# A change to a kernel

A Trainium2 kernel in raw Bass for eight cores. Each change is traced through the code before it is run; then its result is given, and at the end why.

## The inputs

From the reference program:

~~~python
D_MODEL = 1024
BATCH = 8
SEQ = 4096
DEPTH = 1
CHUNK = 64
Q_BLOCK = 128
N_MEM = 256
HEAD_DIM = 64
A_HEADS = 4
A_QK_DIM = HEAD_DIM
A_V_DIM = 2 * HEAD_DIM
B_HEADS = 8
B_DIM = HEAD_DIM
B_LEFT_CHUNKS = 8
B_BAND = B_LEFT_CHUNKS + 1
REL_CLIP = 128
C_HEADS = 4
C_DIM = 128
D_FF = 2816
ROPE_THETA = 10000.0
EPS = 1e-6
NEG = -1e30
N_BRANCH = 3
A_Q = A_HEADS * 2 * A_QK_DIM
A_V = A_HEADS * A_V_DIM
B_W = B_HEADS * B_DIM
C_W = C_HEADS * C_DIM
BRANCH_W = 512
IN_COLS = 2 * A_Q + A_V + 3 * B_W + C_W
def setup_inputs(seed: int = 0) -> dict:
    key = jax.random.key(seed)
    ks = iter(jax.random.split(key, 40))
    L, D, F = DEPTH, D_MODEL, D_FF
    def w(shape, fan_in):
        return jax.random.normal(next(ks), shape, jnp.float32) * (fan_in ** -0.5)
    def gain(shape):
        return 1.0 + 0.01 * jax.random.normal(next(ks), shape, jnp.float32)
    def small(shape, s):
        return s * jax.random.normal(next(ks), shape, jnp.float32)
    return {
        "x": jax.random.normal(next(ks), (BATCH, SEQ, D), jnp.float32),
        "mem": jax.random.normal(next(ks), (BATCH, N_MEM, D), jnp.float32),
        "ffn1_norm": gain((L, D)),
        "ffn1_wg": w((L, D, F), D),
        "ffn1_wu": w((L, D, F), D),
        "ffn1_wd": w((L, F, D), F),
        "mix_norm": gain((L, D)),
        "w_in": w((L, D, IN_COLS), D),
        "a_q_norm": gain((L, A_QK_DIM)),
        "a_k_norm": gain((L, A_QK_DIM)),
        "a_lambda": small((L, 4, A_QK_DIM), 0.1),
        "a_sub_norm": gain((L, A_V_DIM)),
        "b_q_norm": gain((L, B_DIM)),
        "b_k_norm": gain((L, B_DIM)),
        "b_rel_bias": small((L, B_HEADS, 2 * REL_CLIP + 1), 0.1),
        "mem_norm": gain((L, D)),
        "w_mem_kv": w((L, D, 2 * C_W), D),
        "c_q_norm": gain((L, C_DIM)),
        "c_k_norm": gain((L, C_DIM)),
        "w_gate": w((L, D, N_BRANCH * D), D),
        "b_gate": small((L, N_BRANCH * D), 0.01),
        "w_branch": w((L, N_BRANCH, BRANCH_W, D), BRANCH_W),
        "w_out": w((L, D, D), D),
        "ffn2_norm": gain((L, D)),
        "ffn2_wg": w((L, D, F), D),
        "ffn2_wu": w((L, D, F), D),
        "ffn2_wd": w((L, F, D), F),
        "final_norm": gain((L, D)),
    }
~~~

## The kernel

This version passes the check below. Parts that the changes do not touch are left out, as marked.

~~~python
import math
from contextlib import ExitStack
import numpy as np
import concourse.bass as bass
import concourse.mybir as mybir
from concourse.bass_utils import run_bass_kernel_spmd
F32 = mybir.dt.float32
BF16 = mybir.dt.bfloat16
AF = mybir.ActivationFunctionType
ALU = mybir.AluOpType
AX = mybir.AxisListType.X
D = 1024
SEQ = 4096
NMEM = 256
DFF = 2816
NFC = DFF // 128
T = 512
EPS = 1e-6
NSLOT = 4
SLOTW = 4096
LA = 6
LAMBDA_INIT = 0.8 - 0.6 * math.exp(-0.3 * 0)
PV_FFN1, PV_MIX, PV_FFN2, PV_FIN, PV_MEMN = 0, 8, 16, 24, 32
PV_BG = 40
PV_AQ, PV_AK, PV_ASUB, PV_BQ, PV_BK, PV_CQ, PV_CK = 64, 65, 66, 67, 68, 69, 70
PV_SUBROW = 72
PV_LAM = 200
AVW = 130
NPV = PV_LAM + 256
CM_INV1024, CM_BD64, CM_C128, CM_ONES, CM_IDENT, CM_ROT, CM_MASKA, CM_ONESL, CM_ONESR, CM_SEL0, CM_SEL1 = range(11)
NCM = 11
NEG = -30000.0
SM_NEGLAM, SM_GSUB, SM_EPS, SM_ONE = 0, 1, 2, 8
CSCALE = 128.0 ** -0.5
def _fm(w, c0, cw=128):
    k = w.shape[0]
    nk = k // 128
    return np.ascontiguousarray(
        w[:, c0:c0 + cw].reshape(nk, 128, cw).transpose(1, 0, 2).reshape(128, nk * cw))
def build_units():
    units = []
    units.append(("mk", 4096))
    units.append(("mv", 4096))
    for f in (1, 2):
        for i in range(11):
            units.append((f"ffn{f}_up{i}", 4096))
        for dc in range(8):
            units.append((f"ffn{f}_dn{dc}", NFC * 128))
        if f == 1:
            for nm in ("ak", "av", "aq", "bk", "bv", "bq", "cq"):
# ... lines 51 to 63 left out
UNITS, UOFF, WALLW = build_units()
# ... lines 65 to 104 left out
    def colmajor(v):
        return v.reshape(8, 128).T
# ... lines 107 to 161 left out
    def then_inc(self, sem, value=1):
        return self
    def wait_ge(self, sem, value):
        return self
    def matmul(self, *a, **k):
        return self
    def activation(self, *a, **k):
        return self
    def copy(self, *a, **k):
        return self
    def mul(self, *a, **k):
        return self
    def tensor_tensor(self, *a, **k):
        return self
    def scalar_tensor_tensor(self, *a, **k):
        return self
    def tensor_scalar(self, *a, **k):
        return self
    def tensor_copy(self, *a, **k):
        return self
    def reciprocal(self, *a, **k):
        return self
    def reduce_sum(self, *a, **k):
        return self
    def memset(self, *a, **k):
        return self
    def dma_start(self, *a, **k):
        return self
class Waits:
    def __init__(self, e):
        self.e = e
        self.seen = {}
    def wait_ge(self, name, sem, value):
        if value > self.seen.get(name, 0):
            self.seen[name] = value
            self.e.wait_ge(sem, value)
class Values:
    def __init__(self):
        self.sem = {}
        self.names = []
        self.value = {}
        self.bank = {}
        self.dry = True
        self.restart()
    def restart(self):
        self.count = {}
        self.tenants = [0] * 8
    def _sem(self, name):
        if self.dry and name not in self.names:
            self.names.append(name)
        return self.sem.get(name)
    def sig(self, name, *key):
        n = self.count[name] = self.count.get(name, 0) + 1
        assert self.dry or self.value[(name, *key)] == n
        self.value[(name, *key)] = n
        return self._sem(name), 1
    def dsig(self, name, *key):
        n = self.count[name] = self.count.get(name, 0) + 16
        assert self.dry or self.value[(name, *key)] == n
        self.value[(name, *key)] = n
        return self._sem(name), 16
    def at(self, name, *key):
        return name, self._sem(name), (self.value.get((name, *key), 1) if self.dry else self.value[(name, *key)])
    def vacant(self, key, bank):
        n = self.tenants[bank]
        assert self.dry or self.bank[key] == (bank, n)
        self.bank[key] = (bank, n)
        self.tenants[bank] += 1
        return f"free{bank}", self._sem(f"free{bank}"), n
    def filled(self, key):
        return self.sig(f"full{self.bank[key][0]}", key)
    def full(self, key):
        return self.at(f"full{self.bank[key][0]}", key)
    def release(self, key):
        return self._sem(f"free{self.bank[key][0]}"), 1
    def released(self, key):
        b, n = self.bank.get(key, (0, 0))
        return f"free{b}", self._sem(f"free{b}"), n + 1
class Rotation:
    def __init__(self, banks):
        self.n = 0
        self.over(banks)
    def over(self, banks):
        self.banks = list(banks)
        return self
    def take(self):
        b = self.banks[self.n % len(self.banks)]
        self.n += 1
        return b
JOBS = [(nm, i) for nm in ("ak", "av", "aq", "bk", "bv", "bq", "cq") for i in range(4)]
ROPED = ("ak", "aq")
TOKEN_MAJOR = ("av", "bv")
FM = [i for i, (nm, _) in enumerate(JOBS) if nm not in TOKEN_MAJOR]
RP = [i for i, (nm, _) in enumerate(JOBS) if nm in ROPED]
JOB = {j: i for i, j in enumerate(JOBS)}
JOB_CM = {"ak": CM_BD64, "aq": CM_BD64, "bk": CM_BD64, "bq": CM_BD64, "cq": CM_C128}
JOB_PV = {"ak": PV_AK, "aq": PV_AQ, "bk": PV_BK, "bq": PV_BQ, "cq": PV_CQ}
def build_program(S=SEQ, debug=False):
    NT = S // T
    NKB = S // 128
    nc = bass.Bass("TRN2", target_bir_lowering=False)
    xT = nc.dram_tensor("xT", [D, S], F32, kind="ExternalInput").ap()
    memT = nc.dram_tensor("memT", [D, NMEM], F32, kind="ExternalInput").ap()
    wall = nc.dram_tensor("wall", [128, WALLW], F32, kind="ExternalInput").ap()
    pvec_d = nc.dram_tensor("pvec", [128, NPV], F32, kind="ExternalInput").ap()
    cmat_d = nc.dram_tensor("cmat", [128, NCM * 128], F32, kind="ExternalInput").ap()
    cos_d = nc.dram_tensor("cosT", [128, S], F32, kind="ExternalInput").ap()
    sin_d = nc.dram_tensor("sinT", [128, S], F32, kind="ExternalInput").ap()
    btab_d = nc.dram_tensor("btab", [128, 8, 640], F32, kind="ExternalInput").ap()
    outT = nc.dram_tensor("outT", [D, S], F32, kind="ExternalOutput").ap()
    scr = nc.dram_tensor("scr", [128, WALLW], BF16, kind="Internal").ap()
    es = ExitStack()
    def sb(name, shape, dt):
        return es.enter_context(nc.sbuf_tensor(name, shape, dt))
    akT = sb("akT", [128, 4, S], BF16)
    avc = sb("avc", [128, NKB, 4, AVW], BF16)
    bkT = sb("bkT", [128, 4, 1024], BF16)
    bvc = sb("bvc", [128, 8, 512], BF16)
    x_sb = sb("x_sb", [128, 8, T], F32)
    hT = sb("hT", [128, 8, T], BF16)
    U = sb("U", [128, 24, T], BF16)
    wring = sb("wring", [128, NSLOT, SLOTW], BF16)
    cos_sb = sb("cos_sb", [128, T], F32)
    sin_sb = sb("sin_sb", [128, T], F32)
    BT = sb("BT", [128, 8, 640], BF16)
    mkT = sb("mkT", [128, 4, NMEM], BF16)
    mvc = sb("mvc", [128, 2, 512], BF16)
    cm = sb("cm", [128, NCM, 128], BF16)
    pv = sb("pv", [128, NPV], F32)
    sm = sb("sm", [128, 16], F32)
    smb = sb("smb", [128, 24], F32)
    asm = sb("asm", [128, 16], F32)
    sqh = sb("sqh", [128, 2, T], BF16)
    ftmp = sb("ftmp", [128, 6, T], F32)
    etmp = sb("etmp", [128, 6, T], BF16)
    qn = sb("qn", [128, 2, T], BF16)
    ps = [es.enter_context(nc.psum_tensor(f"psb{i}", [128, 512], F32)) for i in range(8)]
    def hid(fc):
        return U[:, fc, :]
    def C(i, m=128):
        return cm[:, i, 0:m]
    def aqT(h):
        return U[:, h, :]
    def bqT(c):
        return U[:, 4 + c, :]
    def cqT(h):
        return U[:, 8 + h, :]
    def oT(n, k):
        return U[:, 12 + 4 * n + k, :]
    def yT(k):
        return U[:, k, :]
    Uf = U[:, 8:24, :].bitcast(F32).rearrange("p (k a) c -> p k (a c)", a=2)
    xflat = x_sb[:, :, :].rearrange("p a b -> p (a b)")
    rn = ftmp[:, 5, :]
    eps_ap = sm[:, SM_EPS:SM_EPS + 1]
    oraw = ftmp[:, 0:3, :].rearrange("p a b -> p (a b)")[:, 0:1032].rearrange("p (a c) -> p a c", c=129)
    odiff = ftmp[:, 5, :].rearrange("p (a c) -> p a c", c=128)
    osqr = oraw[:, 0:4, 0:128]
    onorm = sqh[:, 0, :].rearrange("p (a c) -> p a c", c=128)
    gsub_row = pv[:, PV_SUBROW:PV_SUBROW + 128]
    one_ap = sm[:, SM_ONE:SM_ONE + 1]
    def gain(col):
        return pv[:, col:col + 1]
    def job_dst(t, nm, i):
        if nm == "ak":
            return akT[:, i, t * T:(t + 1) * T]
        if nm == "aq":
            return aqT(i)
        if nm == "bk":
            return bkT[:, i, (t % 2) * T:(t % 2) * T + T]
        if nm == "bq":
            return bqT(i)
        if nm == "cq":
            return cqT(i)
        if nm == "av":
            return avc[:, t * 4 + i, :, 0:128]
        return bvc[:, (t * 4 + i) % 8, :]
    per_tile = [f"ffn1_up{i}" for i in range(11)] + [f"ffn1_dn{dc}" for dc in range(8)]
    per_tile += ["in_ak", "in_av", "in_aq", "in_bk", "in_bv", "in_bq", "in_cq"]
    for dc in range(8):
        per_tile.append(f"gate{dc}")
        if dc % 2 == 0:
            per_tile.append(f"br{dc // 2}")
    per_tile += ["wo0", "wo1"]
    per_tile += [f"ffn2_up{i}" for i in range(11)] + [f"ffn2_dn{dc}" for dc in range(8)]
    stream = ["mk", "mv"] + per_tile * NT
    PT = len(per_tile)
    UIDX = {nm: k for k, (nm, w) in enumerate(UNITS)}
    unit_end = {}
    V = Values()
    sig, dsig, at = V.sig, V.dsig, V.at
    vacant, filled, full, release, released = V.vacant, V.filled, V.full, V.release, V.released
    NORM_GAIN = (PV_FFN1, PV_MIX, PV_FFN2, PV_FIN)
    def b_blocks(t):
        return list(range(max(0, 4 * t - 4), 4 * t + 4))
    def b_cols(t, j):
        qlo, qhi = max(j, 4 * t), min(j + 4, 4 * t + 3)
        return qlo, qhi, (qlo - 4 * t) * 128, (qhi - 4 * t + 1) * 128
    def bank_of(key):
        return ps[V.bank[key][0]]
    def tick(tails):
        for g in list(tails):
            if next(g, "end") == "end":
                tails.remove(g)
    def pe_program(e):
        q = Waits(e)
        pos = [0]
        def unit(name):
            i = pos[0]
            assert stream[i] == name, (stream[i], name)
            pos[0] += 1
            q.wait_ge(*at(f"w{i % NSLOT}", i))
            return i
        def Wv(i, off, n):
            return wring[:, i % NSLOT, off:off + n]
        def stat_mm(t, n, kc, square):
            key = ("st", t, n)
            if kc == 0:
                q.wait_ge(*vacant(key, 7))
            mm = e.matmul(ps[7][:, :], C(CM_INV1024), square, start=(kc == 0), stop=(kc == 7), skip_group_check=True)
            if kc == 7:
                mm.then_inc(*filled(key))
            else:
                mm.then_inc(*sig("statmm", t, n, kc))
        def memory():
            nb = Rotation(range(8))
            q.wait_ge(*at("cm"))
            key = ("ms",)
            q.wait_ge(*vacant(key, b := nb.take()))
            for kc in range(8):
                q.wait_ge(*at("msq", kc // 4))
                mm = e.matmul(ps[b][:, 0:NMEM], C(CM_INV1024), U[:, kc, 0:NMEM], start=(kc == 0), stop=(kc == 7))
            mm.then_inc(*filled(key))
            i = unit("mk")
            for h in range(4):
                key = ("mk", h)
                q.wait_ge(*vacant(key, b := nb.take()))
                for kc in range(8):
                    q.wait_ge(*at("mh", kc))
                    mm = e.matmul(ps[b][:, 0:NMEM], Wv(i, (h * 8 + kc) * 128, 128), hT[:, kc, 0:NMEM],
                                  start=(kc == 0), stop=(kc == 7))
                mm.then_inc(*filled(key))
                key = ("mkst", h)
                q.wait_ge(*vacant(key, b := nb.take()))
                q.wait_ge(*at("mksq", h))
                e.matmul(ps[b][:, 0:NMEM], C(CM_C128), sqh[:, h % 2, 0:NMEM], start=True, stop=True).then_inc(*filled(key))
            unit_end[i] = ("mk", 3)
            i = unit("mv")
            for mb in range(2):
                key = ("mv", mb)
                q.wait_ge(*vacant(key, b := nb.take()))
                for kc in range(8):
                    mm = e.matmul(ps[b][:, :], hT[:, kc, mb * 128:(mb + 1) * 128], Wv(i, kc * 512, 512),
                                  start=(kc == 0), stop=(kc == 7))
                mm.then_inc(*filled(key))
            unit_end[i] = ("mv", 1)
        def ffn(t, f):
            nb = Rotation(range(7))
            n_in, n_out = (0, 1) if f == 1 else (2, 3)
            for fc in range(NFC):
                if fc % 2 == 0:
                    i = unit(f"ffn{f}_up{fc // 2}")
                for part in range(2):
                    key = ("gu"[part], t, f, fc)
                    q.wait_ge(*vacant(key, b := nb.take()))
                    for kc in range(8):
                        q.wait_ge(*at("h", t, n_in, kc))
                        mm = e.matmul(ps[b][:, :], Wv(i, ((2 * (fc % 2) + part) * 8 + kc) * 128, 128), hT[:, kc, :],
                                      start=(kc == 0), stop=(kc == 7))
                    mm.then_inc(*filled(key))
                unit_end[i] = key
            for dc in range(8):
                i = unit(f"ffn{f}_dn{dc}")
                key = ("dn", t, f, dc)
                q.wait_ge(*vacant(key, b := nb.take()))
                for fc in range(NFC):
                    q.wait_ge(*released(("u", t, f, fc)))
                    mm = e.matmul(ps[b][:, :], Wv(i, fc * 128, 128), hid(fc), start=(fc == 0), stop=(fc == NFC - 1))
                mm.then_inc(*filled(key))
                unit_end[i] = key
                if dc >= 1:
                    q.wait_ge(*at("xsq", t, n_out, dc - 1))
                    stat_mm(t, n_out, dc - 1, U[:, 22 + (dc - 1) % 2, :])
            q.wait_ge(*at("xsq", t, n_out, 7))
            stat_mm(t, n_out, 7, U[:, 23, :])
        def projections(t):
            nb = Rotation(range(8))
            slot = {}
            for step in range(len(JOBS) + 2):
                if step < len(JOBS):
                    nm, ci = JOBS[step]
                    if ci == 0:
                        slot[nm] = unit(f"in_{nm}")
                    i = slot[nm]
                    key = ("pj", t, step)
                    q.wait_ge(*vacant(key, b := nb.take()))
                    for kc in range(8):
                        q.wait_ge(*at("h", t, 1, kc))
                        if nm in TOKEN_MAJOR:
                            mm = e.matmul(ps[b][:, :], hT[:, kc, ci * 128:(ci + 1) * 128], Wv(i, kc * 512, 512),
                                          start=(kc == 0), stop=(kc == 7))
                        else:
                            mm = e.matmul(ps[b][:, :], Wv(i, (ci * 8 + kc) * 128, 128), hT[:, kc, :],
                                          start=(kc == 0), stop=(kc == 7))
                    mm.then_inc(*filled(key))
                    unit_end[i] = key
                if step - 1 in FM:
                    key = ("hs", t, step - 1)
                    q.wait_ge(*vacant(key, b := nb.take()))
                    q.wait_ge(*at("hsq", t, step - 1))
                    e.matmul(ps[b][:, :], C(JOB_CM[JOBS[step - 1][0]]), sqh[:, FM.index(step - 1) % 2, :],
                             start=True, stop=True).then_inc(*filled(key))
                if step - 2 in RP:
                    key = ("rt", t, step - 2)
                    q.wait_ge(*vacant(key, b := nb.take()))
                    q.wait_ge(*released(("pj", t, step - 2)))
                    e.matmul(ps[b][:, :], C(CM_ROT), qn[:, RP.index(step - 2) % 2, :],
                             start=True, stop=True).then_inc(*filled(key))
        def a_tail(t, h, nb):
            for _ in range(11):
                yield
            key = ("otr", t, h)
            q.wait_ge(*vacant(key, b := nb.take()))
            q.wait_ge(*at("onorm", t, h))
            for qb in range(4):
                mm = e.matmul(ps[b][:, qb * 128:qb * 128 + 128], onorm[:, qb, :], C(CM_IDENT), start=(qb == 0),
                              stop=(qb == 3), skip_group_check=True)
            mm.then_inc(*filled(key))
            yield
        def attention_a(t, tails, nb):
            nkb = 4 * t + 4
            order = [(h, j) for h in range(4) for j in range(nkb)]
            q.wait_ge(*at("vones"))
            def weighted(n):
                h, j = order[n]
                qb0 = max(j - 4 * t, 0)
                if j == 0:
                    for x in range(3):
                        q.wait_ge(*vacant(("ao", t, h, x), x))
                if j >= 4 * t:
                    q.wait_ge(*released(("pj", t, JOB["av", j - 4 * t])))
                for comp in range(2):
                    E = etmp[:, (2 * n + comp) % 6, :]
                    q.wait_ge(*released(("aS", t, h, j, comp)))
                    for qb in range(qb0, 4):
                        g = 4 * comp + qb
                        mm = e.matmul(ps[g // 3][:, (g % 3) * 129:(g % 3) * 129 + 129], E[:, qb * 128:qb * 128 + 128],
                                      avc[:, j, h, 0:129], start=(j == 0 and g % 3 == 0), stop=(j == nkb - 1),
                                      skip_group_check=True)
                mm.then_inc(*sig("apv", t, h, j))
            for n, (h, j) in enumerate(order):
                q.wait_ge(*at("rope", t, JOB["aq", h]))
                q.wait_ge(*at("rope", t, JOB["ak", h]))
                c0 = max(j - 4 * t, 0) * 128
                diag = j >= 4 * t
                bs = []
                for comp in range(2):
                    q.wait_ge(*vacant(("aS", t, h, j, comp), b := nb.take()))
                    bs.append(b)
                for comp in range(2):
                    rows = slice(comp * 64, comp * 64 + 64)
                    mm = e.matmul(ps[bs[comp]][:, c0:T], akT[rows, h, j * 128:(j + 1) * 128], aqT(h)[rows, c0:T],
                                  start=True, stop=not diag, skip_group_check=True)
                    if diag:
                        mm = e.matmul(ps[bs[comp]][:, c0:c0 + 128], C(CM_IDENT), C(CM_MASKA), start=False,
                                      stop=True, skip_group_check=True)
                    mm.then_inc(*filled(("aS", t, h, j, comp)))
                if n >= 2:
                    weighted(n - 2)
                tick(tails)
                if j == nkb - 1:
                    while tails:
                        tick(tails)
                    g = a_tail(t, h, nb)
                    next(g)
                    tails.append(g)
            weighted(len(order) - 2)
            weighted(len(order) - 1)
        def attention_b(t, tails, nb):
            nb.over((4, 5, 6, 7))
            js = b_blocks(t)
            for cc in range(4):
                bo = (cc % 2) * 2
                q.wait_ge(*vacant(("bO", t, cc), bo))
                q.wait_ge(*vacant(("bs", t, cc), bo + 1))
                q.wait_ge(*released(("pj", t, JOB["bq", cc])))
                q.wait_ge(*released(("pj", t, JOB["bk", cc])))
                q.wait_ge(*released(("pj", t, JOB["bv", 3])))
                for half in range(2):
                    rows = slice(half * 64, half * 64 + 64)
                    hb = 2 * cc + half
                    def weighted(k):
                        j = js[k]
                        _, _, c0, c1 = b_cols(t, j)
                        E = etmp[:, ((cc * 2 + half) * len(js) + k) % 6, c0:c1]
                        q.wait_ge(*at("bE", t, cc, half, j))
                        e.matmul(ps[bo][rows, c0:c1], bvc[:, j % 8, hb * 64:(hb + 1) * 64], E, start=(k == 0),
                                 stop=(k == len(js) - 1), skip_group_check=True, tile_position=(0, half * 64))
                        e.matmul(ps[bo + 1][rows, c0:c1], C(CM_ONES, 64), E, start=(k == 0),
                                 stop=(k == len(js) - 1), skip_group_check=True,
                                 tile_position=(0, half * 64)).then_inc(*sig("bpv", t, cc, half, j))
                    for k, j in enumerate(js):
                        _, _, c0, c1 = b_cols(t, j)
                        key = ("bS", t, cc, half, j)
                        q.wait_ge(*vacant(key, b := nb.take()))
                        e.matmul(ps[b][:, c0:c1], bkT[rows, cc, (j % 8) * 128:(j % 8 + 1) * 128], bqT(cc)[rows, c0:c1],
                                 start=True, stop=True).then_inc(*filled(key))
                        tick(tails)
                        if k >= 2:
                            weighted(k - 2)
                    weighted(len(js) - 2)
                    weighted(len(js) - 1)
            while tails:
                tick(tails)
        def attention_c(t):
            nb = Rotation((4, 5, 6, 7))
            for h in range(4):
                bo = (h % 2) * 2
                q.wait_ge(*released(("pj", t, JOB["cq", h])))
                q.wait_ge(*released(("mk", h)))
                q.wait_ge(*released(("mv", 1)))
                for mb in range(2):
                    key = ("cS", t, h, mb)
                    q.wait_ge(*vacant(key, b := nb.take()))
                    e.matmul(ps[b][:, :], mkT[:, h, mb * 128:(mb + 1) * 128], cqT(h),
                             start=True, stop=True).then_inc(*filled(key))
                q.wait_ge(*vacant(("cO", t, h), bo))
                q.wait_ge(*vacant(("cs", t, h), bo + 1))
                for mb in range(2):
                    E = etmp[:, (2 * h + mb) % 6, :]
                    q.wait_ge(*released(("cS", t, h, mb)))
                    e.matmul(ps[bo][:, :], mvc[:, mb, h * 128:(h + 1) * 128], E, start=(mb == 0), stop=(mb == 1))
                    mm = e.matmul(ps[bo + 1][:, :], C(CM_ONES), E, start=(mb == 0), stop=(mb == 1))
                    mm.then_inc(*sig("cpv", t, h, mb))
        def gates(t):
            nb = Rotation(range(7))
            for dc in range(8):
                i = unit(f"gate{dc}")
                if dc % 2 == 0:
                    ib = unit(f"br{dc // 2}")
                for n in range(3):
                    key = ("pg", t, dc, n)
                    q.wait_ge(*vacant(key, b := nb.take()))
                    for kc in range(8):
                        mm = e.matmul(ps[b][:, :], Wv(i, (n * 8 + kc) * 128, 128), hT[:, kc, :],
                                      start=(kc == 0), stop=(kc == 7))
                    mm.then_inc(*filled(key))
                unit_end[i] = key
                for n in range(3):
                    key = ("pb", t, dc, n)
                    q.wait_ge(*vacant(key, b := nb.take()))
                    for kc in range(4):
                        if n == 0:
                            q.wait_ge(*released(("otr", t, kc)))
                        else:
                            q.wait_ge(*released((("bO", "cO")[n - 1], t, kc)))
                        mm = e.matmul(ps[b][:, :], Wv(ib, (((dc % 2) * 3 + n) * 4 + kc) * 128, 128), oT(n, kc),
                                      start=(kc == 0), stop=(kc == 3))
                    mm.then_inc(*filled(key))
                unit_end[ib] = key
            for dc in range(8):
                if dc % 4 == 0:
                    i = unit(f"wo{dc // 4}")
                key = ("po", t, dc)
                q.wait_ge(*vacant(key, b := nb.take()))
                for kc in range(8):
                    q.wait_ge(*at("y", t, kc))
                    mm = e.matmul(ps[b][:, :], Wv(i, ((dc % 4) * 8 + kc) * 128, 128), yT(kc),
                                  start=(kc == 0), stop=(kc == 7))
                mm.then_inc(*filled(key))
                unit_end[i] = key
                if dc >= 1:
                    q.wait_ge(*at("xsq", t, 2, dc - 1))
                    stat_mm(t, 2, dc - 1, U[:, 22 + (dc - 1) % 2, :])
            q.wait_ge(*at("xsq", t, 2, 7))
            stat_mm(t, 2, 7, U[:, 23, :])
        memory()
        for t in range(NT):
            for kc in range(8):
                q.wait_ge(*at("x0sq" + "ad"[kc % 2], t, kc))
                stat_mm(t, 0, kc, U[:, kc, :])
            ffn(t, 1)
            projections(t)
            tails, nb = [], Rotation((3, 4, 5, 6, 7))
            attention_a(t, tails, nb)
            attention_b(t, tails, nb)
            attention_c(t)
            gates(t)
            ffn(t, 2)
    def act_program(e):
        q = Waits(e)
        def setup():
            q.wait_ge(*at("lamsum", 1))
            e.activation(out=sm[:, 6:8], in_=sm[:, 4:6], func=AF.Exp).then_inc(*sig("lamexp"))
            for hh in range(2):
                q.wait_ge(*at("bt", hh))
                stg = xflat[:, 0:2560].rearrange("p (h c) -> p h c", h=4)
                e.mul(out=BT[:, hh * 4:(hh + 1) * 4, :], in_=stg, mul=8.0).then_inc(*sig("btcopy", hh))
            q.wait_ge(*at("btmask", 1))
            e.activation(out=BT[:, :, :], in_=BT[:, :, :], func=AF.Exp, scale=0.125).then_inc(*sig("btexp"))
        def rstd(out, p, key, name, *event):
            e.activation(out=out, in_=p, func=AF.Ln, bias=eps_ap, scale=1.0).then_inc(*release(key))
            q.wait_ge(*released(key))
            e.activation(out=out, in_=out, func=AF.Exp, scale=-0.5).then_inc(*sig(name, *event))
        def memory():
            q.wait_ge(*at("memx"))
            for g in range(2):
                e.activation(out=U[:, 4 * g:4 * g + 4, 0:NMEM], in_=x_sb[:, 4 * g:4 * g + 4, 0:NMEM],
                             func=AF.Square, scale=1.0).then_inc(*sig("msq", g))
            q.wait_ge(*at("ones"))
            q.wait_ge(*full(("ms",)))
            rstd(rn[:, 0:NMEM], bank_of(("ms",))[:, 0:NMEM], ("ms",), "mr")
            for h in range(4):
                key = ("mk", h)
                q.wait_ge(*full(key))
                e.activation(out=sqh[:, h % 2, 0:NMEM], in_=bank_of(key)[:, 0:NMEM], func=AF.Square,
                             scale=1.0).then_inc(*sig("mksq", h))
                q.wait_ge(*full(("mkst", h)))
                if h >= 2:
                    q.wait_ge(*released(("mk", h - 2)))
                rstd(ftmp[:, h % 2, 0:NMEM], bank_of(("mkst", h))[:, 0:NMEM], ("mkst", h), "mkr", h)
            for mb in range(2):
                q.wait_ge(*full(("mv", mb)))
                e.copy(out=mvc[:, mb, :], in_=bank_of(("mv", mb))[:, :]).then_inc(*release(("mv", mb)))
        def x_square(t, n, dc, key):
            q.wait_ge(*released(key))
            if dc >= 2:
                q.wait_ge(*at("statmm", t, n, dc - 2))
            e.activation(out=U[:, 22 + dc % 2, :], in_=x_sb[:, dc, :], func=AF.Square,
                         scale=1.0).then_inc(*sig("xsq", t, n, dc))
        def norm(t, n):
            key = ("st", t, n)
            q.wait_ge(*full(key))
            if n > 0:
                q.wait_ge(*at("h", t, n - 1, 7))
# ... lines 697 to 699 left out
        def ffn(t, f):
            for fc in range(NFC):
                sg = ftmp[:, fc % 3, :]
                if fc >= 3:
                    q.wait_ge(*released(("u", t, f, fc - 3)))
                q.wait_ge(*full(("g", t, f, fc)))
                e.activation(out=sg, in_=bank_of(("g", t, f, fc))[:, :], func=AF.Exp,
                             scale=-1.0).then_inc(*sig("sig1", t, f, fc))
                q.wait_ge(*at("sig1", t, f, fc))
                e.activation(out=sg, in_=sg, func=AF.Ln, bias=one_ap, scale=1.0).then_inc(*sig("sig2", t, f, fc))
                q.wait_ge(*at("sig2", t, f, fc))
                e.activation(out=sg, in_=sg, func=AF.Exp, scale=-1.0).then_inc(*sig("sig3", t, f, fc))
            n = 1 if f == 1 else 3
            for dc in range(8):
                x_square(t, n, dc, ("dn", t, f, dc))
            norm(t, n)
        def projections(t):
            for step in range(len(JOBS) + 1):
                if step < len(JOBS):
                    nm, ci = JOBS[step]
                    key = ("pj", t, step)
                    q.wait_ge(*full(key))
                    if nm == "av":
                        e.copy(out=job_dst(t, nm, ci),
                               in_=bank_of(key)[:, :].rearrange("p (a c) -> p a c", c=128)).then_inc(*release(key))
                    elif nm == "bv":
                        e.copy(out=job_dst(t, nm, ci), in_=bank_of(key)[:, :]).then_inc(*release(key))
                    else:
                        m = FM.index(step)
                        if m >= 2:
                            q.wait_ge(*full(("hs", t, FM[m - 2])))
                        e.activation(out=sqh[:, m % 2, :], in_=bank_of(key)[:, :], func=AF.Square,
                                     scale=1.0).then_inc(*sig("hsq", t, step))
                if step - 1 in FM:
                    m = FM.index(step - 1)
                    q.wait_ge(*full(("hs", t, step - 1)))
                    if m >= 2:
                        q.wait_ge(*released(("pj", t, FM[m - 2])))
                    rstd(ftmp[:, m % 2, :], bank_of(("hs", t, step - 1))[:, :], ("hs", t, step - 1), "hr", t, step - 1)
        def a_tail(t, h):
            yield
            yield
            yield
            if h >= 1:
                q.wait_ge(*released(("otr", t, h - 1)))
            q.wait_ge(*at("apv", t, h, 4 * t + 3))
            e.copy(out=oraw[:, 6:8, :], in_=ps[2][:, 0:258].rearrange("p (a c) -> p a c", c=129)).then_inc(
                *release(("ao", t, h, 2)))
            for _ in range(5):
                yield
            q.wait_ge(*at("oss", t, h))
            e.activation(out=asm[:, 12:16], in_=asm[:, 8:12], func=AF.Ln, bias=eps_ap,
                         scale=1.0 / 128).then_inc(*sig("oln", t, h))
            q.wait_ge(*at("oln", t, h))
            e.activation(out=asm[:, 12:16], in_=asm[:, 12:16], func=AF.Exp, scale=-0.5).then_inc(*sig("or", t, h))
            yield
        def attention_a(t, tails):
            nkb = 4 * t + 4
            for h in range(4):
                for j in range(nkb):
                    c0 = max(j - 4 * t, 0) * 128
                    if h * nkb + j >= 3:
                        ph, pj = divmod(h * nkb + j - 3, nkb)
                        q.wait_ge(*at("apv", t, ph, pj))
                    for comp in range(2):
                        key = ("aS", t, h, j, comp)
                        q.wait_ge(*full(key))
                        e.activation(out=etmp[:, ((h * nkb + j) * 2 + comp) % 6, c0:T], in_=bank_of(key)[:, c0:T],
                                     func=AF.Exp, scale=0.125).then_inc(*release(key))
                    tick(tails)
                while tails:
                    tick(tails)
                g = a_tail(t, h)
                next(g)
                tails.append(g)
        def b_tail(t, cc):
            rb = ftmp[:, 3 + cc % 2, :]
            q.wait_ge(*at("bpv", t, cc, 1, 4 * t + 3))
            if cc >= 2:
                q.wait_ge(*released(("bO", t, cc - 2)))
            e.activation(out=rb, in_=ps[(cc % 2) * 2 + 1][:, :], func=AF.Ln, scale=1.0).then_inc(*release(("bs", t, cc)))
            yield
            q.wait_ge(*released(("bs", t, cc)))
            e.activation(out=rb, in_=rb, func=AF.Exp, scale=-1.0).then_inc(*sig("br", t, cc))
            yield
        def attention_b(t, tails):
            js = b_blocks(t)
            order = [(cc, half, j) for cc in range(4) for half in range(2) for j in js]
            for n, (cc, half, j) in enumerate(order):
                _, _, c0, c1 = b_cols(t, j)
                key = ("bS", t, cc, half, j)
                if n >= 6:
                    q.wait_ge(*at("bpv", t, *order[n - 6]))
                q.wait_ge(*full(key))
                e.activation(out=etmp[:, n % 6, c0:c1], in_=bank_of(key)[:, c0:c1], func=AF.Exp,
                             scale=0.125).then_inc(*release(key))
                tick(tails)
                if half == 1 and j == js[-1]:
                    g = b_tail(t, cc)
                    next(g)
                    tails.append(g)
            while tails:
                tick(tails)
        def attention_c(t):
            for h in range(4):
                rc = ftmp[:, h % 2, :]
                for mb in range(2):
                    key = ("cS", t, h, mb)
                    if h == 3:
                        q.wait_ge(*at("cpv", t, 0, mb))
                    q.wait_ge(*full(key))
                    e.activation(out=etmp[:, (2 * h + mb) % 6, :], in_=bank_of(key)[:, :], func=AF.Exp,
                                 scale=CSCALE).then_inc(*release(key))
                q.wait_ge(*at("cpv", t, h, 1))
                if h >= 2:
                    q.wait_ge(*released(("cO", t, h - 2)))
                e.activation(out=rc, in_=ps[(h % 2) * 2 + 1][:, :], func=AF.Ln, scale=1.0).then_inc(*release(("cs", t, h)))
                q.wait_ge(*released(("cs", t, h)))
                e.activation(out=rc, in_=rc, func=AF.Exp, scale=-1.0).then_inc(*sig("cr", t, h))
        def gates(t):
            for dc in range(8):
                for n in range(3):
                    key = ("pg", t, dc, n)
                    gf = ftmp[:, n, :]
                    if n < 2:
                        q.wait_ge(*released(("cO", t, 2 + n)))
                    q.wait_ge(*full(key))
                    e.activation(out=gf, in_=bank_of(key)[:, :], func=AF.Exp, bias=smb[:, dc * 3 + n:dc * 3 + n + 1],
                                 scale=-1.0).then_inc(*release(key))
                    q.wait_ge(*released(key))
                    e.activation(out=gf, in_=gf, func=AF.Ln, bias=one_ap, scale=1.0).then_inc(*sig("gate2", t, dc, n))
                    if dc >= 2:
                        q.wait_ge(*at("y", t, dc - 2))
                    q.wait_ge(*at("gate2", t, dc, n))
                    e.activation(out=etmp[:, (dc * 3 + n) % 6, :], in_=gf, func=AF.Exp,
                                 scale=-1.0).then_inc(*sig("gate3", t, dc, n))
            for dc in range(8):
                x_square(t, 2, dc, ("po", t, dc))
            norm(t, 2)
        setup()
        memory()
        for t in range(NT):
            for kc in range(0, 8, 2):
                q.wait_ge(*at(f"xl{kc // 4}", t))
                e.activation(out=U[:, kc, :], in_=x_sb[:, kc, :], func=AF.Square,
                             scale=1.0).then_inc(*sig("x0sqa", t, kc))
            norm(t, 0)
            ffn(t, 1)
# ... lines 848 to 854 left out
    def dve_program(e):
# ... lines 856 to 879 left out
        def memory():
# ... lines 881 to 884 left out
            for h in range(4):
                q.wait_ge(*at("mkr", h))
                e.scalar_tensor_tensor(out=mkT[:, h, :], in0=bank_of(("mk", h))[:, 0:NMEM], scalar=gain(PV_CK),
                                       in1=ftmp[:, h % 2, 0:NMEM], op0=ALU.mult,
                                       op1=ALU.mult).then_inc(*release(("mk", h)))
        def norm(t, n):
            q.wait_ge(*at("r", t, n))
            if n == 0 and t == 0:
                q.wait_ge(*full(("mv", 1)))
            for kc in range(8):
                dst = hT[:, kc, :] if n < 3 else Uf[:, kc, :]
                e.scalar_tensor_tensor(out=dst, in0=x_sb[:, kc, :], scalar=gain(NORM_GAIN[n] + kc), in1=rn,
                                       op0=ALU.mult, op1=ALU.mult).then_inc(*sig("h", t, n, kc))
        def ffn(t, f):
            for fc in range(NFC):
                sg = ftmp[:, fc % 3, :]
                kg, ku = ("g", t, f, fc), ("u", t, f, fc)
                q.wait_ge(*at("sig3", t, f, fc))
                e.tensor_tensor(out=sg, in0=sg, in1=bank_of(kg)[:, :], op=ALU.mult).then_inc(*release(kg))
                q.wait_ge(*full(ku))
                q.wait_ge(*released(kg))
                if f == 1 and fc == 8 and t > 0:
                    q.wait_ge(*at("st", t - 1))
                e.tensor_tensor(out=hid(fc), in0=sg, in1=bank_of(ku)[:, :], op=ALU.mult).then_inc(*release(ku))
            for dc in range(8):
                key = ("dn", t, f, dc)
                q.wait_ge(*full(key))
                e.scalar_tensor_tensor(out=x_sb[:, dc, :], in0=bank_of(key)[:, :], scalar=0.5, in1=x_sb[:, dc, :],
                                       op0=ALU.mult, op1=ALU.add).then_inc(*release(key))
            norm(t, 1 if f == 1 else 3)
        def projections(t):
            for step in range(len(JOBS) + 2):
                if step - 1 in FM:
                    nm, ci = JOBS[step - 1]
                    m = FM.index(step - 1)
                    key = ("pj", t, step - 1)
                    dst = job_dst(t, nm, ci)
                    if nm in ROPED:
                        k = RP.index(step - 1)
                        dst = qn[:, k % 2, :]
                        if k >= 2:
                            q.wait_ge(*full(("rt", t, RP[k - 2])))
                            q.wait_ge(*at("t1", t, RP[k - 2]))
                    q.wait_ge(*at("hr", t, step - 1))
                    e.scalar_tensor_tensor(out=dst, in0=bank_of(key)[:, :], scalar=gain(JOB_PV[nm]),
                                           in1=ftmp[:, m % 2, :], op0=ALU.mult, op1=ALU.mult).then_inc(*release(key))
                if step - 2 in RP:
                    i = step - 2
                    nm, ci = JOBS[i]
                    t1, t2 = ftmp[:, 2 + RP.index(i) % 2, :], ftmp[:, 4, :]
                    key = ("rt", t, i)
                    q.wait_ge(*at("sin", t))
                    q.wait_ge(*full(key))
                    if RP.index(i) >= 1:
                        q.wait_ge(*at("rope", t, RP[RP.index(i) - 1]))
                    e.tensor_tensor(out=t2, in0=bank_of(key)[:, :], in1=sin_sb[:, :], op=ALU.mult).then_inc(*release(key))
                    q.wait_ge(*at("t1", t, i))
                    q.wait_ge(*released(key))
                    e.tensor_tensor(out=job_dst(t, nm, ci), in0=t1, in1=t2, op=ALU.add).then_inc(*sig("rope", t, i))
        def a_tail(t, h):
            q.wait_ge(*at("apv", t, h, 4 * t + 3))
            for x in range(2):
                e.tensor_copy(out=oraw[:, 3 * x:3 * x + 3, :],
                              in_=ps[x][:, 0:387].rearrange("p (a c) -> p a c", c=129)).then_inc(*release(("ao", t, h, x)))
            for x in range(3):
                q.wait_ge(*released(("ao", t, h, x)))
            e.reciprocal(out=asm[:, 0:8], in_=oraw[:, :, 128]).then_inc(*sig("orec", t, h))
            q.wait_ge(*at("orec", t, h))
            e.tensor_scalar(out=asm[:, 4:8], in0=asm[:, 4:8], scalar1=sm[:, SM_NEGLAM:SM_NEGLAM + 1], scalar2=None,
                            op0=ALU.mult).then_inc(*sig("olam", t, h))
            q.wait_ge(*at("olam", t, h))
            e.tensor_tensor(out=oraw[:, :, 0:128], in0=oraw[:, :, 0:128],
                            in1=asm[:, 0:8].unsqueeze(2).to_broadcast([128, 8, 128]), op=ALU.mult).then_inc(*sig("osc", t, h))
            q.wait_ge(*at("osc", t, h))
            e.tensor_tensor(out=odiff, in0=oraw[:, 0:4, 0:128], in1=oraw[:, 4:8, 0:128],
                            op=ALU.add).then_inc(*sig("od", t, h))
            q.wait_ge(*at("od", t, h))
            e.tensor_tensor(out=osqr, in0=odiff, in1=odiff, op=ALU.mult).then_inc(*sig("osq", t, h))
            q.wait_ge(*at("osq", t, h))
            e.reduce_sum(out=asm[:, 8:12], in_=osqr, axis=AX).then_inc(*sig("oss", t, h))
            for _ in range(9):
                yield
            q.wait_ge(*at("or", t, h))
            for qb in range(4):
                mm = e.scalar_tensor_tensor(out=onorm[:, qb, :], in0=odiff[:, qb, :], scalar=asm[:, 12 + qb:13 + qb],
                                            in1=gsub_row, op0=ALU.mult, op1=ALU.mult)
            mm.then_inc(*sig("onorm", t, h))
            yield
            yield
            yield
            key = ("otr", t, h)
            q.wait_ge(*full(key))
            e.tensor_copy(out=oT(0, h), in_=bank_of(key)[:, :]).then_inc(*release(key))
            yield
        def attention_a(t, tails):
            for h in range(4):
                for j in range(4 * t + 4):
                    tick(tails)
                while tails:
                    tick(tails)
                g = a_tail(t, h)
                next(g)
                tails.append(g)
# ... lines 988 to 994 left out
        def attention_b(t, tails):
            js = b_blocks(t)
            order = [(cc, half, j) for cc in range(4) for half in range(2) for j in js]
            for n, (cc, half, j) in enumerate(order):
                qlo, qhi, c0, c1 = b_cols(t, j)
                E = etmp[:, n % 6, c0:c1]
                q.wait_ge(*at("btexp"))
                q.wait_ge(*released(("bS", t, cc, half, j)))
                e.tensor_tensor(out=E, in0=E, in1=BT[:, 2 * cc + half, (qlo - j) * 128:(qhi - j + 1) * 128],
                                op=ALU.mult).then_inc(*sig("bE", t, cc, half, j))
                tick(tails)
                if half == 1 and j == js[-1]:
                    g = b_tail(t, cc)
                    next(g)
                    tails.append(g)
            while tails:
                tick(tails)
        def attention_c(t):
            for h in range(4):
                q.wait_ge(*at("cr", t, h))
                e.tensor_tensor(out=oT(2, h), in0=ps[(h % 2) * 2][:, :], in1=ftmp[:, h % 2, :],
                                op=ALU.mult).then_inc(*release(("cO", t, h)))
        def gates(t):
            fa, fb = ftmp[:, 3, :], ftmp[:, 4, :]
            for dc in range(8):
                for n in range(3):
                    key = ("pb", t, dc, n)
                    q.wait_ge(*at("gate3", t, dc, n))
                    q.wait_ge(*full(key))
                    if n == 0 and dc >= 1:
                        q.wait_ge(*at("y", t, dc - 1))
                    if n == 2:
                        q.wait_ge(*at("ysum", t, dc))
                    e.tensor_tensor(out=(fa, fb, fb)[n], in0=etmp[:, (dc * 3 + n) % 6, :], in1=bank_of(key)[:, :],
                                    op=ALU.mult).then_inc(*release(key))
                    if n == 1:
                        q.wait_ge(*released(("pb", t, dc, 0)))
                        q.wait_ge(*released(key))
                        e.tensor_tensor(out=fa, in0=fa, in1=fb, op=ALU.add).then_inc(*sig("ysum", t, dc))
                q.wait_ge(*released(key))
                e.tensor_tensor(out=yT(dc), in0=fa, in1=fb, op=ALU.add).then_inc(*sig("y", t, dc))
            for dc in range(8):
                key = ("po", t, dc)
                q.wait_ge(*full(key))
                e.tensor_tensor(out=x_sb[:, dc, :], in0=bank_of(key)[:, :], in1=x_sb[:, dc, :],
                                op=ALU.add).then_inc(*release(key))
            norm(t, 2)
# ... lines 1042 to 1124 left out
    dry = Dry()
    for program in (pe_program, act_program, dve_program, pool_program, sp_program):
        program(dry)
    V.dry = False
    V.restart()
    for name in V.names:
        V.sem[name] = es.enter_context(nc.semaphore(f"s_{name}"))
    block = es.enter_context(nc.Block())
    @block.tensor
    def _(e):
        pe_program(e)
    @block.scalar
    def _(e):
        act_program(e)
    @block.vector
    def _(e):
        dve_program(e)
    @block.gpsimd
    def _(e):
        pool_program(e)
    @block.sync
    def _(e):
        sp_program(e)
# ... lines 1148 to 1167 left out
def kernel(**inputs):
    x = np.asarray(inputs["x"])
    B, S, _ = x.shape
# ... lines 1171 to 1179 left out
~~~

## The check

Each version is built for the chip and then run in the instruction-level simulator with its race detector on. The run must end, and the outputs must be finite and agree with the reference within bounds. A version can fail by a data race, a semaphore race, a deadlock, NaN or inf, wrong values, a read of memory that it has not written, or a refusal by the build. The simulator fills memory that was never written with NaN and refuses most reads of bytes that still belong to an earlier tile.

## Change 1, to the kernel above

~~~diff
--- before.py
+++ after.py
@@ -26,6 +26,7 @@
 PV_SUBROW = 72
 PV_LAM = 200
 AVW = 130
+BVW = 66
 NPV = PV_LAM + 256
 CM_INV1024, CM_BD64, CM_C128, CM_ONES, CM_IDENT, CM_ROT, CM_MASKA, CM_ONESL, CM_ONESR, CM_SEL0, CM_SEL1 = range(11)
 NCM = 11
@@ -206,6 +207,7 @@
     def restart(self):
         self.count = {}
         self.tenants = [0] * 8
+        self.need = [(b, 0) for b in range(8)]
     def _sem(self, name):
         if self.dry and name not in self.names:
             self.names.append(name)
@@ -223,11 +225,16 @@
     def at(self, name, *key):
         return name, self._sem(name), (self.value.get((name, *key), 1) if self.dry else self.value[(name, *key)])
     def vacant(self, key, bank):
-        n = self.tenants[bank]
-        assert self.dry or self.bank[key] == (bank, n)
-        self.bank[key] = (bank, n)
+        b, n = self.need[bank]
+        self.bank[key] = (bank, self.tenants[bank])
         self.tenants[bank] += 1
-        return f"free{bank}", self._sem(f"free{bank}"), n
+        self.need[bank] = (bank, self.tenants[bank])
+        return f"free{b}", self._sem(f"free{b}"), n
+    def beside(self, key, bank):
+        b, n = self.need[bank]
+        first, k = self.bank[key]
+        self.need[bank] = (first, k + 1)
+        return f"free{b}", self._sem(f"free{b}"), n
     def filled(self, key):
         return self.sig(f"full{self.bank[key][0]}", key)
     def full(self, key):
@@ -295,7 +302,8 @@
     ftmp = sb("ftmp", [128, 6, T], F32)
     etmp = sb("etmp", [128, 6, T], BF16)
     qn = sb("qn", [128, 2, T], BF16)
-    ps = [es.enter_context(nc.psum_tensor(f"psb{i}", [128, 512], F32)) for i in range(8)]
+    psall = es.enter_context(nc.psum_tensor("psall", [128, 8, 512], F32))
+    ps = [psall[:, i, :] for i in range(8)]
     def hid(fc):
         return U[:, fc, :]
     def C(i, m=128):
@@ -310,6 +318,7 @@
         return U[:, 12 + 4 * n + k, :]
     def yT(k):
         return U[:, k, :]
+    eb = etmp[:, :, :].rearrange("p (s h) c -> p s h c", h=2)
     Uf = U[:, 8:24, :].bitcast(F32).rearrange("p (k a) c -> p k (a c)", a=2)
     xflat = x_sb[:, :, :].rearrange("p a b -> p (a b)")
     rn = ftmp[:, 5, :]
@@ -350,7 +359,7 @@
     unit_end = {}
     V = Values()
     sig, dsig, at = V.sig, V.dsig, V.at
-    vacant, filled, full, release, released = V.vacant, V.filled, V.full, V.release, V.released
+    vacant, beside, filled, full, release, released = V.vacant, V.beside, V.filled, V.full, V.release, V.released
     NORM_GAIN = (PV_FFN1, PV_MIX, PV_FFN2, PV_FIN)
     def b_blocks(t):
         return list(range(max(0, 4 * t - 4), 4 * t + 4))
@@ -488,7 +497,7 @@
                               stop=(qb == 3), skip_group_check=True)
             mm.then_inc(*filled(key))
             yield
-        def attention_a(t, tails, nb):
+        def attention_a(t, tails, nb, nbb):
             nkb = 4 * t + 4
             order = [(h, j) for h in range(4) for j in range(nkb)]
             q.wait_ge(*at("vones"))
@@ -502,7 +511,7 @@
                     q.wait_ge(*released(("pj", t, JOB["av", j - 4 * t])))
                 for comp in range(2):
                     E = etmp[:, (2 * n + comp) % 6, :]
-                    q.wait_ge(*released(("aS", t, h, j, comp)))
+                    q.wait_ge(*released(("aS", t, h, j)))
                     for qb in range(qb0, 4):
                         g = 4 * comp + qb
                         mm = e.matmul(ps[g // 3][:, (g % 3) * 129:(g % 3) * 129 + 129], E[:, qb * 128:qb * 128 + 128],
@@ -514,25 +523,24 @@
                 q.wait_ge(*at("rope", t, JOB["ak", h]))
                 c0 = max(j - 4 * t, 0) * 128
                 diag = j >= 4 * t
-                bs = []
-                for comp in range(2):
-                    q.wait_ge(*vacant(("aS", t, h, j, comp), b := nb.take()))
-                    bs.append(b)
+                key = ("aS", t, h, j)
+                q.wait_ge(*vacant(key, b := nb.take()))
+                q.wait_ge(*beside(key, b + 1))
                 for comp in range(2):
                     rows = slice(comp * 64, comp * 64 + 64)
-                    mm = e.matmul(ps[bs[comp]][:, c0:T], akT[rows, h, j * 128:(j + 1) * 128], aqT(h)[rows, c0:T],
+                    mm = e.matmul(ps[b + comp][:, c0:T], akT[rows, h, j * 128:(j + 1) * 128], aqT(h)[rows, c0:T],
                                   start=True, stop=not diag, skip_group_check=True)
                     if diag:
-                        mm = e.matmul(ps[bs[comp]][:, c0:c0 + 128], C(CM_IDENT), C(CM_MASKA), start=False,
+                        mm = e.matmul(ps[b + comp][:, c0:c0 + 128], C(CM_IDENT), C(CM_MASKA), start=False,
                                       stop=True, skip_group_check=True)
-                    mm.then_inc(*filled(("aS", t, h, j, comp)))
+                mm.then_inc(*filled(key))
                 if n >= 2:
                     weighted(n - 2)
                 tick(tails)
                 if j == nkb - 1:
                     while tails:
                         tick(tails)
-                    g = a_tail(t, h, nb)
+                    g = a_tail(t, h, Rotation((3,)) if h < 3 else nbb)
                     next(g)
                     tails.append(g)
             weighted(len(order) - 2)
@@ -642,9 +650,10 @@
                 stat_mm(t, 0, kc, U[:, kc, :])
             ffn(t, 1)
             projections(t)
-            tails, nb = [], Rotation((3, 4, 5, 6, 7))
-            attention_a(t, tails, nb)
-            attention_b(t, tails, nb)
+            tails, nb = [], Rotation((4, 6))
+            nbb = Rotation((4, 5, 6, 7))
+            attention_a(t, tails, nb, nbb)
+            attention_b(t, tails, nbb)
             attention_c(t)
             gates(t)
             ffn(t, 2)
@@ -761,11 +770,11 @@
                     if h * nkb + j >= 3:
                         ph, pj = divmod(h * nkb + j - 3, nkb)
                         q.wait_ge(*at("apv", t, ph, pj))
-                    for comp in range(2):
-                        key = ("aS", t, h, j, comp)
-                        q.wait_ge(*full(key))
-                        e.activation(out=etmp[:, ((h * nkb + j) * 2 + comp) % 6, c0:T], in_=bank_of(key)[:, c0:T],
-                                     func=AF.Exp, scale=0.125).then_inc(*release(key))
+                    key = ("aS", t, h, j)
+                    q.wait_ge(*full(key))
+                    b = V.bank.get(key, (0, 0))[0]
+                    e.activation(out=eb[:, (h * nkb + j) % 3, :, c0:T], in_=psall[:, b:b + 2, c0:T],
+                                 func=AF.Exp, scale=0.125).then_inc(*release(key))
                     tick(tails)
                 while tails:
                     tick(tails)
~~~

### Trace

**Step 1. Hunks in order.**
- `BVW = 66`: a constant; no printed line reads it.
- `need` in `restart`: per bank, the (semaphore, value) its next tenant waits for, starting at `(b, 0)`.
- `vacant` takes its wait from `need`; the dry-run assert goes. `beside` ties a second bank to a key.
- `psall` `[128, 8, 512]` F32 replaces eight PSUM tensors; `ps[i]` are views.
- `eb`: view of `etmp` as `[128, 3, 2, 512]`.
- PE `attention_a`: one key per (h, j) over banks b and b+1; one `filled`; the transpose goes to bank 3 for h < 3, to `nbb` for h = 3.
- PE main: `nb = Rotation((4, 6))`, `nbb = Rotation((4, 5, 6, 7))`.
- ACT `attention_a`: one exp over two banks into two `etmp` slots.

**Step 2. Does the new accounting give the right wait?** Suppose bank 4 has had 10 tenants and bank 5 has had 12. `vacant(key, 4)` returns `free4 >= 10`, sets `bank[key] = (4, 10)` and `need[4] = (4, 11)`. `beside(key, 5)` returns `free5 >= 12` and sets `need[5] = (4, 11)`. The exp's `release(key)` brings `free4` to 11. Two trips later `vacant` waits `free4 >= 11`, and `beside` returns `free4 >= 11` again, which `Waits` drops as seen. Bank 5's own count stays 12. In attention B, `vacant(bS, 5)` returns `free4 >= 11` or its later value, stores `(5, 12)` and sets `need[5] = (5, 13)`; its release makes `free5` 13. The counts agree at every handover.

**Step 3. Can a different increment meet such a wait?** Another increment of `free4` beyond k+1 needs a newer tenant of bank 4, and PE admits that tenant only after `free4 >= k+1`. No release can run ahead of its grant. `full4` grows once per tenant through `sig`; `beside` never touches `full5`. The semaphore question closes on `need[bank] = (first, k + 1)`.

**Step 4. Dry and real passes.** ACT reads `V.bank.get(key, (0, 0))[0]`. `pe_program` is first in the dry tuple, and `@block.tensor` precedes `@block.scalar`, so the key holds 4 or 6 by then. `V.restart()` resets `need`, so the real pass repeats the same banks. The lost assert compared equal values only.

**Step 5. Is one `filled` enough for two banks?** The increment sits on comp 1's last matmul: the mask on a diagonal block, the score otherwise. Comp 0's matmuls come earlier on PE. The Trainium skill's TensorE page says that matmuls start and complete in program order, so the last increment covers bank b. The two comps lie in different row groups and may overlap, but write different banks, b and b+1. The mask matmuls keep their order and their own bank.

**Step 6. Is the two-bank exp legal, and do its shapes agree?** Input `psall[:, b:b+2, c0:T]` is `[128, 2, 512-c0]`, a bank stride of 512 elements. Output `eb[:, n % 3, :, c0:T]` has the same shape, with slots 2(n%3) and 2(n%3)+1. PE reads `etmp[:, (2 * n + comp) % 6, :]`: for n = 4, slots 2 and 3, and the exp wrote group 1, slots 2 and 3. The largest read is 1024 fp32 per partition. The skill's errata page says that one instruction may read multiple PSUM banks on trn2. b is 4 or 6, so b+2 is at most 8. Columns below c0 are not read by PE, because `qb` starts at `qb0`. Legal, and every byte read has been written.

**Step 7. PSUM layout.** 8 × 512 × 4 = 16,384 bytes per partition, exactly the 16 KiB there is, and the same total as before. Each view is 2,048 bytes, starting on a bank boundary, so each matmul stays in one bank.

**Step 8. `etmp` reuse.** The exp at n ≥ 3 waits `apv` n−3, whose increment follows both comps' reads of that group. For the first exps of attention B, which have no `bpv` wait below n = 6, `full(bS)` follows PE's last `weighted`, in order. Closed on PE completion order.

**Step 9. Do the fewer score buffers deadlock?** Score n waits the exp of n−2; that exp waits `apv` n−5, issued in trip n−3. On banks, trip 0 waits only for projection tenants, which ACT and DVE release without attention. At t = 0, h = 1, j = 2, `weighted` of (1, 0) waits banks 0 to 2. ACT's tail copies bank 2 after exp (1, 2), whose score was issued first in the same trip, and whose `apv` wait, (0, 3), was issued in the trip for (1, 1). DVE copies banks 0 and 1 on the same `apv`. It advances. In trip (1, 3) PE drains the tail and waits `onorm`; ACT has score (1, 3) filled and reaches `or`, and DVE needs only that. No cycle.

**Step 10. Bank 3.** The new `Rotation((3,))` gives h = 0, 1, 2 the same bank. Head h+1's `vacant` waits head h's `otr` release, done by DVE before it begins the next `a_tail`. Scores no longer use bank 3. In attention B, cc = 1 takes bank 3 as `bo + 1` and waits the release of `otr` 2. Closed by the `vacant` there.

**Step 11. Head 3's tail in attention B, t = 0.** PE's twelfth advance falls after score index 10 and takes the 12th bank of `nbb`. It waits `onorm`, which DVE issues after its `bE` of index 8; that needs exp 8, hence `bpv` of index 2, already issued. DVE copies the transpose after `bE` 12. The same bank is next wanted by score 14, after score 12 is filled. Before that, DVE's first part waits ACT's copy of bank 2 after exp 2; score 2 precedes `weighted(0)` on PE, so that copy is reachable. No cycle. Later tiles have eight blocks and more slack.

**Step 12. Left-out lines.** `pool_program`, `sp_program` and both `norm` bodies are partly or wholly unseen; nothing printed shows them using the old five-part key.

**Step 13. Weighing.** No step leaves a fault. The riskiest new access is the exp over banks b and b+1, closed for bank b+1 by `q.wait_ge(*beside(key, b + 1))` before the write, and by the single in-order `mm.then_inc(*filled(key))` before the read. A pass is forecast; the remaining doubt is the builder's treatment of one eight-bank PSUM tensor.

Verdict before the run: it passes the check (chance of passing: 90 in 100).

### Result

The version passed the check. It also gave the right result on a Trainium2 chip.

## Why change 1 passed

A near version deadlocked:

~~~text
DeadlockException: Deadlock detected!
simulate(): machine quiescent with 5 timeline(s) still parked — deadlock:
  Core 0: ACT waits for PE, PE waits for ACT.
  Core 0: ACT is stuck at I-26366 (EventSemaphore, just before kernel.py:802): s_full7 (Sem120) is 12 and must be >= 13. PE I-1365 (Matmult, kernel.py:575) would add 1, but comes 10 instructions after I-1355, where PE is stuck; 212 more instructions would add to it.
  Core 0: PE is stuck at I-1355 (EventSemaphore, just before kernel.py:496): s_free3 (Sem111) is 18 and must be >= 19. ACT I-26379 (Activation, kernel.py:788) would add 1, but comes 13 instructions after I-26366, where ACT is stuck; 278 more instructions would add to it.
[cut]
~~~

From that version to this one:

~~~diff
--- before.py
+++ after.py
@@ -498,5 +498,5 @@
             mm.then_inc(*filled(key))
             yield
-        def attention_a(t, tails, nb):
+        def attention_a(t, tails, nb, nbb):
             nkb = 4 * t + 4
             order = [(h, j) for h in range(4) for j in range(nkb)]
@@ -541,5 +541,5 @@
                     while tails:
                         tick(tails)
-                    g = a_tail(t, h, Rotation((3,)))
+                    g = a_tail(t, h, Rotation((3,)) if h < 3 else nbb)
                     next(g)
                     tails.append(g)
@@ -652,6 +652,7 @@
             projections(t)
             tails, nb = [], Rotation((4, 6))
-            attention_a(t, tails, nb)
-            attention_b(t, tails, Rotation((4, 5, 6, 7)))
+            nbb = Rotation((4, 5, 6, 7))
+            attention_a(t, tails, nb, nbb)
+            attention_b(t, tails, nbb)
             attention_c(t)
             gates(t)
~~~

The easiest place to break is head 3's transpose, which `a_tail` issues inside attention B. The line that keeps it right is `Rotation((3,)) if h < 3 else nbb`.

At t = 0 each cc covers 8 scores. PE's tail reaches `vacant` for `otr` in the tick after score index 10, in cc = 1. By then `vacant(("bs", t, cc), bo + 1)` has granted bank 3 to `bs` of cc = 1.

In the near version the transpose then needs that tenant released. ACT releases it only after all of cc = 1, whose remaining scores PE issues after the tail.

The message matches the count. Bank 3's tenants are 1 in memory, 7 in ffn, 7 in projections and 3 transposes, so `bs` is granted at 18 and the transpose needs 19: `s_free3` "is 18 and must be >= 19". ACT waits for `s_full7` at 13: 10 earlier fills, then scores 3, 7 and 11, so score index 11 is missing. The ACT release named, 13 instructions after the wait where ACT is stuck, is the `bs` Ln in `b_tail`: it is the only release of that tenant.

With `nbb` the transpose is the 12th take, bank 7, whose last tenant, score 7, ACT can release. The old kernel's shared `nb`, after `nb.over((4, 5, 6, 7))`, gave the same protection. The deciding rule, that a tail must not await a bank whose release depends on later instructions of its own queue, comes from the code and the message.

The trace in hindsight. Step 11 decided it: head 3's transpose takes the 12th bank of `nbb`, and every wait around it is met. It did not name that bank, 7, nor set it against bank 3, which cc = 1 already holds. Step 13 ranked the two-bank exp as the riskiest access instead.

Step 11 is false in "DVE copies the transpose after `bE` 12". `onorm` comes at index 8 and three yields follow, so the copy comes after `bE` 11.

The result settles the doubt of step 13 about one eight-bank PSUM tensor: it builds and runs. Step 12 left unseen bodies open, and the run shows no fault from them. It is false in "both `norm` bodies": DVE's `norm` is printed whole and only ACT's is cut, while DVE's `b_tail`, which its `attention_b` calls, is not printed and is not listed. Step 4 gives a wrong ground for the repeated banks: they repeat because `pe_program` builds each `Rotation` anew, and `need` fixes only the semaphore and count that are awaited.

To carry over. When PSUM banks are reassigned, follow each delayed tail into the phase where it really runs, and check that its bank is not held there by a tenant whose release depends on instructions queued behind the tail.
